# A change to a kernel

A Trainium2 kernel in raw Bass. Each change is traced through the code before it is run; then its result is given, and at the end why.

## The inputs

From the reference program:

~~~python
D_MODEL = 1024
BATCH = 1
SEQ = 256
DEPTH = 1
CHUNK = 64
D_MIX = D_MODEL
GM_GROUPS = 8
GM_GROUP_DIM = 64
GM_WIDTH = GM_GROUPS * GM_GROUP_DIM
GM_BLOCK = 128
DN_HEADS = 4
DN_HEAD_DIM = 128
DN_WIDTH = DN_HEADS * DN_HEAD_DIM
DN_CONV = 4
D_IN = 2 * GM_WIDTH + 4 * DN_WIDTH + 2 * DN_HEADS
D_FF = 2816
EPS = 1e-6
DEPTH_2 = 2
HEAD_DIM = 64
FOX_HEADS = 8
FOX_WIDTH = FOX_HEADS * HEAD_DIM
POOL_GROUPS = 4
POOL_WINDOWS = (2, 4, 8, 16)
POOL_WIDTH = D_MODEL - FOX_WIDTH
POOL_GROUP_DIM = POOL_WIDTH // POOL_GROUPS
Q_BLOCK = 128
IN_COLS = 4 * FOX_WIDTH + FOX_HEADS + POOL_WIDTH
SPLITS = (FOX_WIDTH, 2 * FOX_WIDTH, 3 * FOX_WIDTH, 4 * FOX_WIDTH, 4 * FOX_WIDTH + FOX_HEADS)
RWKV_HEADS = D_MODEL // HEAD_DIM
DECAY_LORA = 64
AAA_LORA = 64
MV_LORA = 32
GATE_LORA = 160
D_FF_2 = -(-(8 * D_MODEL) // (3 * 256)) * 256
RMS_EPS = 1e-6
GN_EPS = 64e-5
N_EVEN = (DEPTH_2 + 1) // 2
N_ODD = DEPTH_2 // 2
_drawn_inputs = setup_inputs
def setup_inputs(seed=0):
    out = dict(first_inputs(seed))
    for name, value in second_inputs(seed + 1).items():
        if name != "x":
            out[name + "_2"] = value
    return out
def setup_inputs(seed=0):
    import zlib
    import numpy as np
    out = dict(_drawn_inputs(seed))
    spreads = {}
    factors = {'gm_ln_b': 6.432,
     'hy_q_gain_2': 4.054,
     'hy_k_gain_2': 4.273,
     'rw_k_k_2': 6.054,
     'rw_ln_b_2': 6.831}
    for name, (base, spread) in spreads.items():
        noise = np.random.default_rng([zlib.crc32(name.encode()), seed]).standard_normal(out[name].shape)
        drawn = base * np.exp(spread * noise) if base else spread * noise
        out[name] = __import__('jax').numpy.asarray(drawn.astype(out[name].dtype))
    for name, factor in factors.items():
        out[name] = (out[name] * factor).astype(out[name].dtype)
    return out
~~~

## The kernel

This version passes the check below. Parts that the changes do not touch are left out, as marked.

~~~python
import itertools
from contextlib import ExitStack
import numpy as np
import concourse.bass as bass
from concourse import mybir
P = 128
TOK = 256
TT = TOK // P
D = 1024
KT = D // P
FF = 2816
GROUPS = FF // 256
CHUNK_COLS = 2048
RAW = 3
# ... lines 15 to 81 left out
    same = (i // 64) == (j // 64)
# ... lines 83 to 107 left out
    cols, at = [], {}
    n = 0
    for name, m in parts.items():
        at[name] = n
# ... lines 112 to 150 left out
def build(nc, stream, consts, vectors, x_in, rows, kept_x, out):
    names = stream_plan(STAGES)
    CH = {name: c for c, name in enumerate(names)}
# ... lines 154 to 158 left out
    USE = {c: place for place, c in enumerate(use_order)}
    SLOT = {c: c % SPLIT for c in range(NCH)}
# ... lines 161 to 167 left out
    with ctx:
# ... lines 169 to 172 left out
        raw = sb("raw", [P, RAW, CHUNK_COLS])
# ... lines 174 to 185 left out
        with ExitStack() as below:
            f_both = below.enter_context(nc.sbuf_tensor("f_both", [P, 2, KT, TOK], F32R))
            f_hi, f_lo = f_both[:, 0, :, :], f_both[:, 1, :, :]
            below.enter_context(nc.sbuf_tensor("below_keys", [P, KT * TOK], F32))
            key_hi = below.enter_context(nc.sbuf_tensor("key_hi", [P, KT, TOK], F32R))
            key_lo = below.enter_context(nc.sbuf_tensor("key_lo", [P, KT, TOK], F32R))
            below.enter_context(nc.sbuf_tensor("between", [P, H_AT - 5 * KT * TOK], F32))
# ... lines 193 to 196 left out
        psum = ctx.enter_context(nc.psum_tensor("psum", [P, 8, 512], F32))
        def const(name, n=P):
            return con[:, CONST_AT[name]:CONST_AT[name] + n]
# ... lines 200 to 217 left out
        S = {}
        def s(name):
            if name not in S:
                S[name] = sem(name)
            return S[name]
        raw_loaded = [sem(f"raw_loaded{i}") for i in range(RAW)]
# ... lines 224 to 228 left out
        high_made, low_made, chunk_used = S["high_made"], S["low_made"], S["chunk_used"]
# ... lines 230 to 241 left out
        def high(eng, c, i=None):
            loaded, slot = 16 * (c // RAW + 1), SLOT[c]
            used = max((USE[b] + 1 for b in range(c) if SLOT[b] == slot and b not in PLAIN), default=0)
            eng.wait_ge(raw_loaded[c % RAW], loaded if i is None else loaded + 32 * i)
            if used > 0:
                eng.wait_ge(chunk_used, used if i is None else used + 6 * i)
            if names[c] == FOX_NARROW:
                nc.scalar.activation(eight_columns(whi[:, slot, :]), eight_columns(raw[:, c % RAW, :]), ACT.Copy).then_inc(high_made, 1)
            else:
                nc.scalar.activation(whi[:, slot, :], raw[:, c % RAW, :], ACT.Copy).then_inc(high_made, 1)
# ... lines 252 to 282 left out
        def ffn_columns(slot, banks, wait=None):
# ... lines 284 to 289 left out
        def columns_out(slot, bank, hi=hhi, lo=hlo, halves=(0, 1), wait=None):
# ... lines 291 to 301 left out
        def tokens_out(slot, bank, hi=hhi, lo=hlo, n=256, halves=(0, 1), order=range(KT), wait=None, between=None):
# ... lines 303 to 326 left out
        HALVES = [(0, 0), (1, 0), (0, 1), (1, 1)]
# ... lines 328 to 343 left out
        def mean_squares(eng, n, stage):
# ... lines 345 to 354 left out
            nc.scalar.activation(stat[:, 2:4], stat[:, 0:2], ACT.Sqrt, bias=stat[:, 63:64]).then_inc(S["rms_root"], 1)
            eng.wait_ge(S["rms_scale"], scale_at[n] + 2)
            nc.scalar.activation(xn[:, 1, :], x[:, 1, :], ACT.Copy, scale=stat[:, 5:6]).then_inc(s("row1_scaled"), 1)
        def scaled_rows(eng, n):
# ... lines 359 to 362 left out
            nc.vector.reciprocal(stat[:, 4:6], stat[:, 2:4]).then_inc(S["rms_scale"], 1)
            eng.wait_ge(S["rms_scale"], scale_at[n] + 2)
            nc.vector.tensor_scalar(xn[:, 0, :], x[:, 0, :], stat[:, 4:5], None, ALU.mult).then_inc(S["rows_scaled"], 1)
        def halves_scalar(eng, n, stage, gain, h=hhi, amid=None):
            base = 4 * (stage - 1)
            def square(i, ready, to):
                m, half = HALVES[i]
                cols = slice(half * 512, half * 512 + 512)
                eng.wait_ge(x_ready, ready + i + 1)
                nc.scalar.activation(junk[:, m, cols], x[:, m, cols], ACT.Square, scale=1.0 / 32,
                                     accum_out=stat[:, to + 4 * m + half:to + 4 * m + half + 1]).then_inc(S["rms_squares"], 1)
            def high_half(half):
                eng.wait_ge(S["turned"], 4 * n + 2 * half + 2)
# ... lines 376 to 378 left out
            def root(count):
                eng.wait_ge(S["rms_scale"], scale_at[n] + count)
                nc.scalar.activation(stat[:, 2:4], stat[:, 0:2], ACT.Sqrt, bias=stat[:, 63:64]).then_inc(S["rms_root"], 1)
            rms = STAGES[stage - 1][0] == "rms"
            first = base - 4 if rms else base
# ... lines 384 to 413 left out
        def halves_vector(eng, n, stage, gain, R):
# ... lines 415 to 420 left out
            def inverse_root(step, squares, at, to):
# ... lines 422 to 425 left out
                nc.vector.reciprocal(stat[:, to:to + 2], stat[:, 2:4]).then_inc(S["rms_scale"], 1)
# ... lines 427 to 459 left out
        def turn_half(eng, n, ready, i):
            m, half = HALVES[i]
# ... lines 462 to 466 left out
        def first_plain_tiles(eng, name, n, h, tiles, spread=None):
# ... lines 468 to 488 left out
        def right_half(eng, c, g, which, i=None, f=0):
            more = lambda v, k: v if i is None else v + k * i
            eng.wait_ge(chunk_used, more(c + 1, 6))
# ... lines 492 to 494 left out
        def pieces_scalar(eng, n, stage, highs):
# ... lines 496 to 523 left out
            else:
                eng.wait_ge(S["x_loaded"], 16)
                for c in range(2):
                    for j in range(4):
# ... lines 528 to 534 left out
                        nc.scalar.activation(whi[:, c, cols], raw[:, c, cols], ACT.Copy).then_inc(s("first_high"), 1)
# ... lines 536 to 541 left out
            nc.scalar.activation(stat[:, 2:4], stat[:, 0:2], ACT.Sqrt, bias=stat[:, 63:64]).then_inc(S["rms_root"], 1)
# ... lines 543 to 546 left out
        def pieces_vector(eng, n, stage, factor):
# ... lines 548 to 572 left out
            else:
                for j in range(4):
                    first_low(1, j)
                eng.wait_ge(chunk_used, CH[("gate", 0, 0)] + 1)
# ... lines 577 to 583 left out
            nc.vector.reciprocal(stat[:, 4:6], stat[:, 2:4]).then_inc(S["rms_scale"], 1)
# ... lines 585 to 614 left out
        def ffn_tensor(eng, f, n, stage):
# ... lines 616 to 618 left out
            def step(kind, c, g, start=False, stop=False, i=None):
                b, slot, more = g % 2, c % SPLIT, lambda v, k: v if i is None else v + k * i
                eng.wait_ge(low_made, more(LOWS[c], 6))
                if kind == "gate":
# ... lines 623 to 626 left out
                    ffn_columns(slot, GATE_BANKS).then_inc(chunk_used, 1)
                if kind == "up":
                    if g:
                        eng.wait_ge(product, GROUPS * f + more(g, 2))
                    ffn_columns(slot, UP_BANKS).then_inc(chunk_used, 1)
                if kind == "down":
# ... lines 633 to 644 left out
                    mm.then_inc(chunk_used, 1)
# ... lines 646 to 668 left out
            mm.then_inc(chunk_used, 1)
# ... lines 670 to 672 left out
            else:
                ffn_columns(1, UP_BANKS, wait=lambda k: eng.wait_ge(s("first_low"), 4 + k // 2 + 1)).then_inc(chunk_used, 1)
# ... lines 675 to 684 left out
        def ffn_scalar(eng, f, highs):
# ... lines 686 to 691 left out
            def act_highs(c, g, i=None):
                more = lambda v, k: v if i is None else v + k * i
                eng.wait_ge(product, GROUPS * f + more(g + 1, 2))
                if g >= 2:
                    eng.wait_ge(chunk_used, more(c, 6))
# ... lines 697 to 732 left out
        def ffn_vector(eng, f, n, next_lows=None):
# ... lines 734 to 736 left out
            def group(c, g, i=None):
                more = lambda v, k: v if i is None else v + k * i
                b = g % 2
                if (f, g) != (0, 0):
                    eng.wait_ge(chunk_used, more(c + 1, 6))
# ... lines 742 to 747 left out
                eng.wait_ge(chunk_used, more(c + 2, 6))
# ... lines 749 to 767 left out
            for piece, (m, half) in enumerate(HALVES):
                if piece == 3:
                    eng.wait_ge(chunk_used, c0 + 33)
# ... lines 771 to 784 left out
        def bank2(b):
            return psum[:, b, :].rearrange("p (a n) -> p a n", a=2)
# ... lines 787 to 793 left out
        def plain_loaded(eng, c):
            eng.wait_ge(raw_loaded[c % RAW], 16 * (c // RAW + 1))
        def plain_columns(slot, bank, h, wait=None, parts=range(4)):
# ... lines 797 to 804 left out
        def plain_tokens(slot, bank, h, wait=None, n=256, parts=range(4), between=None):
# ... lines 806 to 815 left out
        def project(eng, name, form, **kw):
# ... lines 817 to 823 left out
            form(c % RAW if c in PLAIN else SLOT[c], 6 + q % 2, **kw).then_inc(chunk_used, 1)
        def quarter(eng, name, form, part, h):
# ... lines 826 to 831 left out
            if part == 3:
                mm.then_inc(chunk_used, 1)
        def projected(eng, name):
            eng.wait_ge(chunk_used, USE[CH[name]] + 1)
        def read(ins, name):
            return ins.then_inc(bank_read[proj_bank(name)], 1)
        def add_out(eng, kind, j):
# ... lines 839 to 849 left out
            else:
                nc.vector.tensor_tensor(xs, xs, bank2(LAST_BANKS[kind][j - 2]), ALU.add).then_inc(x_ready, 1)
# ... lines 852 to 858 left out
        def pair_tiles(kind, tiles, first, m, last=None):
# ... lines 860 to 874 left out
        def last_out(eng, kind, n, stage, order=range(KT)):
            c = [CH[(kind, 0, j)] for j in range(4)]
            eng.wait_ge(low_made, LOWS[c[2]])
            tokens_out(SLOT[c[2]], LAST_BANKS[kind][0], order=order).then_inc(chunk_used, 1)
# ... lines 879 to 881 left out
            tokens_out(SLOT[c[3]], LAST_BANKS[kind][1], order=order).then_inc(chunk_used, 1)
            turn_piece(eng, n, stage, 2)
        def out_tensor(eng, kind, ready, order, n, stage):
# ... lines 885 to 898 left out
            for j in range(2):
                single_tiles(kind, j, tiles[-2:]).then_inc(chunk_used, 1)
# ... lines 901 to 958 left out
        def mix1_scalar(eng, highs, st):
            n, stage = norm_of[st], STAGES.index(st)
            eng.dma_start(ws, rows["gm_w_s"].rearrange("g i j -> i g j")).then_inc(s("rows_loaded"), 16)
            eng.dma_start(lnp[:, 0, :], rows["gm_ln_g"].partition_broadcast(P)).then_inc(s("rows_loaded"), 16)
            eng.dma_start(lnp[:, 1, :], rows["gm_ln_b"].partition_broadcast(P)).then_inc(s("rows_loaded"), 16)
            eng.dma_start(gbias, rows["gm_bias"]).then_inc(s("rows_loaded"), 16)
            eng.dma_start(dnn, rows["dn_norm"].partition_broadcast(P)).then_inc(s("rows_loaded"), 16)
            eng.dma_start(alog, rows["gates"].partition_broadcast(P)).then_inc(s("rows_loaded"), 16)
# ... lines 967 to 1012 left out
            nc.scalar.activation(k_len, k_sq, ACT.Sqrt).then_inc(s("m1_root"), 1)
# ... lines 1014 to 1049 left out
            nc.scalar.activation(ort, o_sq, ACT.Sqrt).then_inc(s("m1_root"), 1)
# ... lines 1051 to 1055 left out
            for b in range(2):
                eng.wait_ge(s("m1_oturned"), b + 1)
                nc.scalar.activation(hhi[:, 4 + 2 * b:6 + 2 * b, :], bank2(1 + b), ACT.Copy).then_inc(s("m1_yhi"), 1)
# ... lines 1059 to 1145 left out
            steps(nc.vector.tensor_tensor(TTb, blocks8("block_ident"), TTb, ALU.add))
# ... lines 1147 to 1296 left out
        def mix1_tensor(eng, st):
# ... lines 1298 to 1310 left out
            first_plain_tiles(eng, W_IN(6), n, h_first, range(4, KT), spread=5).then_inc(chunk_used, 1)
            gate_rows(range(4, KT)).then_inc(chunk_used, 1)
# ... lines 1313 to 1328 left out
            def split_quarter(j, part, of_tokens):
# ... lines 1330 to 1336 left out
                if part == 3:
                    mm.then_inc(chunk_used, 1)
# ... lines 1339 to 1365 left out
            def square_sums(t0, bank):
                for m in range(2):
                    for h in range(4):
                        for c in (2 * m, 2 * m + 1):
                            at = 8 * m + 2 * h
                            mm = nc.tensor.matmul(psum[rows_of(c, h), bank, at:at + 2], sq[:, t0 + h, c * 64:c * 64 + 64],
                                                  const("ones")[:, 0:2], start=True, stop=True)
                mm.then_inc(s("m1_sums"), 1)
# ... lines 1374 to 1492 left out
            def mixed(m):
                eng.wait_ge(s("m1_ln"), 1)
                for g in range(8):
                    p0 = (g % 2) * 64
                    mm = nc.tensor.matmul(psum[p0:p0 + 64, MIXED_BANK[m], (g // 2) * P:(g // 2) * P + P],
                                          va[:, m, g * 64:g * 64 + 64], wsT[:, g, :], start=True, stop=True)
                mm.then_inc(s("m1_mixed"), 1)
# ... lines 1500 to 1573 left out
        def fox_scalar(eng, highs, st):
            n, stage = norm_of[st], STAGES.index(st)
            eng.dma_start(fin, rows["final_norm"].partition_broadcast(P)).then_inc(s("rows_loaded"), 16)
            eng.dma_start(pw, rows["pool_w"].rearrange("g c d -> c g d")).then_inc(s("rows_loaded"), 16)
            eng.dma_start(f_bias, rows["f_bias"].rearrange("(h a) -> h a", a=1)).then_inc(s("rows_loaded"), 16)
# ... lines 1579 to 1593 left out
            def root(j):
                eng.wait_ge(s("m2_sums"), j + 1)
                for m in range(2):
                    part, eps = slice(8 * j + 4 * m, 8 * j + 4 * m + 4), (eps_q if j < 2 else eps_k) + m
                    nc.scalar.activation(qk_root[:, part], qk_sq[:, part], ACT.Sqrt, scale=1.0 if j < 2 else 1.0 / 64,
                                         bias=stat[:, eps:eps + 1]).then_inc(s("m2_root"), 1)
# ... lines 1600 to 1669 left out
            eng.wait_ge(chunk_used, CH[N(7)] + 1)
# ... lines 1671 to 1676 left out
            for b in range(2):
                eng.wait_ge(s("m2_oturned"), b + 1)
                nc.scalar.activation(hhi[:, 2 * b:2 * b + 2, :], bank2(2 + b), ACT.Copy).then_inc(s("m2_yhi"), 1)
        def fox_vector(eng, st):
# ... lines 1681 to 1684 left out
            nc.vector.reciprocal(stat[:, 50:52], stat[:, 4:6]).then_inc(s("m2_rms"), 1)
# ... lines 1686 to 1714 left out
            for b in range(2):
                eng.wait_ge(s("m2_turned"), b + 4)
                nc.vector.tensor_copy(fqk[:, 4 + 2 * b:6 + 2 * b, :], bank2(2 + b)).then_inc(s("m2_keys"), 1)
# ... lines 1718 to 1737 left out
            def logits(u):
# ... lines 1739 to 1746 left out
                mask = mask.rearrange("p (a b k) -> p a b k", a=1, b=1).broadcast_to((P, 2, per, keys))
# ... lines 1748 to 1759 left out
            for m in range(2):
                eng.wait_ge(s("m2_pv"), 2 if m == 0 else 6)
                steps(nc.vector.reciprocal(frec[:, 8 * m:8 * m + 8], fsum[:, 8 * m:8 * m + 8]))
                y3 = yo[:, m, :].rearrange("p (h d) -> p h d", h=8)
                steps(nc.vector.tensor_tensor(y3, psum[:, 4 + m, :].rearrange("p (h d) -> p h d", h=8),
                                              frec[:, 8 * m:8 * m + 8].rearrange("p (h a) -> p h a", a=1).broadcast_to((P, 8, 64)),
# ... lines 1766 to 1770 left out
            for b in range(2):
                eng.wait_ge(s("m2_yhi"), 2 * b + 2)
                for g in (2 * b, 2 * b + 1):
                    nc.vector.scalar_tensor_tensor(out=hlo[:, 4 + g, :], in0=bank2(b)[:, g % 2, :],
# ... lines 1775 to 1777 left out
            for b in range(2):
                eng.wait_ge(s("m2_yhi"), 5 + b)
                nc.vector.tensor_tensor(hlo[:, 2 * b:2 * b + 2, :], bank2(2 + b), hhi[:, 2 * b:2 * b + 2, :].bitcast(F32),
                                        ALU.subtract).then_inc(s("m2_ylo"), 1)
        def fox_tensor(eng, st):
# ... lines 1783 to 1791 left out
            for k in range(KT):
# ... lines 1793 to 1797 left out
                for m in range(TT):
                    w, t = (slice(None), c % SPLIT, slice(k * 256, k * 256 + 256)), (slice(None), k, slice(m * P, m * P + P))
                    mm = three_passes(bank2(b)[:, m, :], whi[w], wlo[w], hhi[t], hlo[t], False, (k, m) == (0, 0), k == KT - 1, skip=True)
            mm.then_inc(chunk_used, 1)
            forget(range(4, KT)).then_inc(chunk_used, 1)
# ... lines 1803 to 1810 left out
            def quarter_of(j, part):
# ... lines 1812 to 1817 left out
                if part == 3:
                    mm.then_inc(chunk_used, 1)
# ... lines 1820 to 1911 left out
            for b in range(2):
                for g in (2 * b, 2 * b + 1):
                    mm = nc.tensor.matmul(bank2(b)[:, g % 2, :], pw[:, g, :], pooled[:, g, :], start=True, stop=True)
# ... lines 1915 to 1927 left out
        kk = ar[:, 0, :, :]
        rr = ar[:, 1, :, :]
        kx = area(4096, 8, 256)
        sw = area(6144, 8, 256)
        aa = area(8192, 8, 256)
        vt = area(10240, 2, D)
        roots = area(10240, 8, 256)
# ... lines 1935 to 1941 stand in the diff
        bk = [area(at, 2, D) for at in (6144, 14336)]
        bkT = [[bk[1][:, 0, :], bk[1][:, 1, :]], [area(MORE_AT, 1024), area(21504, 1024)]]
        T_half = [area(12288 + 512 * q, 8, 64) for q in range(2)]
        TTr_half = [[area(13312 + 512 * q, 8, 64) for q in range(2)],
# ... lines 1946 to 1948 left out
        AK = [[area(H_AT + 2048 * m + 1024 * q, 8, P) for q in range(2)] for m in range(2)]
        LT_level = [area(20480 + 512 * q, 8, 64) for q in range(2)]
        R_all, U_all = (area(at, 2, 8, 64) for at in (4096, 5120))
        Z, Z_decayed = area(21504, 8, 64), area(22016, 8, 64)
# ... lines 1953 to 1958 stand in the diff
        ln_shift = area(MORE_AT, D)
        ysq = area(12288, 2, D)
        gm_hi, gm_lo = ahi[:, 1, 0, :], alo[:, 1, 0, :]
# ... lines 1962 to 1965 left out
        FIRST_OF = {0: 4, 4: 0, 5: 8}
        RW = lambda j: ("rw", 0, j)
        L0, L1, L2 = (CH.get(("lora", 0, j)) for j in range(3))
# ... lines 1969 to 1973 left out
        state_summed = {0: (1, 2), 1: (4, 5), 2: (8, 9), 3: (12, 13)}
        y_state_summed = {1: 7, 2: 11, 3: 14}
        def at_level(m, n, q):
# ... lines 1977 to 1987 stand in the diff
            else:
                eng.wait_ge(s(name), 7)
                eng.wait_ge(chunk_used, chunk + 1)
        head_rows = lambda h: slice(64 * h, 64 * h + 64)
        sum_bank = lambda c, h: 6 + (h + c) % 2
        def rwkv_scalar(eng, highs, st):
# ... lines 1994 to 1996 left out
            eng.dma_start(kept_x, x[:, :, :].rearrange("p m d -> p (m d)")).then_inc(s("x_kept"), 16)
# ... lines 1998 to 2002 left out
            for b in range(4):
                eng.wait_ge(s("rw_mixed"), 2 * b + 2)
                nc.scalar.activation(key_hi[:, 2 * b:2 * b + 2, :], variant_x[0][:, 2 * b:2 * b + 2, :], ACT.Copy).then_inc(s("rw_sq"), 1)
# ... lines 2006 to 2014 stand in the diff
                made = bank2(proj_bank(name))
                for i in range(2):
                    k = 2 * j + i
                    ins = nc.scalar.activation(roots[:, k, :], made[:, i, :], ACT.Square, scale=V_AT("k_k", k))
                ins.then_inc(s("rw_sq"), 1)
                for i in range(2):
# ... lines 2021 to 2029 stand in the diff
            eng.wait_ge(s("rw_first"), 3)
            nc.scalar.activation(lw[:, 1, :], psum[:, 1, 0:256], ACT.Sigmoid).then_inc(S["rw_lw"], 1)
            nc.scalar.activation(lw[0:96, 2, :], psum[0:96, 1, 256:512], ACT.Sigmoid).then_inc(S["rw_lw"], 1)
# ... lines 2033 to 2035 left out
            for k in range(8):
# ... lines 2037 to 2039 left out
                nc.scalar.activation(sw[:, k, :], bank2(2 + b)[:, k % 2, :], ACT.Sigmoid, bias=V_AT("w0", k)).then_inc(s("rw_sig"), 1)
                nc.scalar.activation(aa[:, k, :], bank2(4 + b)[:, k % 2, :], ACT.Sigmoid, bias=V_AT("a0", k)).then_inc(s("rw_sig"), 1)
            for j in range(4):
                name = RW(j)
                projected(eng, name)
                eng.wait_ge(s("rw_kx"), 4)
                read(nc.scalar.activation(rr[:, 2 * j:2 * j + 2, :], bank2(proj_bank(name)), ACT.Copy), name)
# ... lines 2047 to 2063 left out
            def copy_r(c, heads=(0, 1)):
                r = slice((c % 2) * 64, (c % 2) * 64 + 64)
                for h in heads:
                    eng.wait_ge(s("rw_state_sum"), state_summed[c][h])
                    nc.scalar.activation(R_all[r, h, :, :].rearrange("p t d -> p (t d)"), psum[head_rows(h), sum_bank(c, h), :], ACT.Copy)\
                        .then_inc(s("rw_r"), 1)
            def copy_u(c, heads=(0, 1)):
                r = slice((c % 2) * 64, (c % 2) * 64 + 64)
                for h in heads:
                    eng.wait_ge(s("rw_usum"), 2 * c + h + 1)
                    nc.scalar.activation(U_all[r, h, :, :].rearrange("p t d -> p (t d)"), psum[head_rows(h), 4 + h, :], ACT.Copy)\
                        .then_inc(s("rw_ub"), 1)
            def copy_y(c):
                m, r = c // 2, slice((c % 2) * 64, (c % 2) * 64 + 64)
                eng.wait_ge(s("rw_late_sum"), LATE_SUMS[("y", c)])
                for h in range(2):
                    nc.scalar.activation(Y[r, m, :].rearrange("p (t h d) -> p t h d", t=8, h=2)[:, :, h, :],
                                         psum[head_rows(h), sum_bank(c, h), :].rearrange("p (t d) -> p t d", t=8), ACT.Copy)\
# ... lines 2082 to 2087 left out
            def late_squares(c):
                r = slice((c % 2) * 64, (c % 2) * 64 + 64)
                eng.wait_ge(s("rw_late_sum"), LATE_SUMS[("y", c)])
                for h in range(2):
                    if c == 3 and h:
                        eng.wait_ge(s("rw_y"), 7)
                    nc.scalar.activation(ysq[r, 1, :].rearrange("p (t h d) -> p t h d", t=8, h=2)[:, :, h, :],
                                         psum[head_rows(h), sum_bank(c, h), :].rearrange("p (t d) -> p t d", t=8), ACT.Square)\
                        .then_inc(s("rw_roots"), 1)
            def deviation(w):
                eng.wait_ge(s("rw_moments"), w + 1)
                hs = slice(8 * w, 8 * w + 8)
                nc.scalar.activation(groot[:, hs], gvar[:, hs], ACT.Sqrt, scale=1.0 / 64, bias=stat[:, 59:60])\
# ... lines 2101 to 2105 left out
            def x_back(m):
                eng.wait_ge(s("rw_out"), 2 * m + 2)
                eng.dma_start(x[:, m, :], kept_x[:, m * D:m * D + D]).then_inc(s("x_kept"), 16)
# ... lines 2109 to 2118 left out
            eng.wait_ge(s("x_kept"), 16)
# ... lines 2120 to 2148 left out
            y_high(3)
            x_back(1)
        def rwkv_vector(eng, st):
            n = norm_of[st]
# ... lines 2153 to 2158 stand in the diff
                nc.vector.scalar_tensor_tensor(out=mixed_x(v)[:, k, :], in0=shifted[:, k, :], scalar=vec[:, mu:mu + 1],
                                               in1=ht[:, k, 1:257], op0=ALU.mult, op1=ALU.add).then_inc(s("rw_mixed"), 1)
            for b in range(4):
                eng.wait_ge(S["h_high"], 8 * n + 2 * b + 2)
# ... lines 2163 to 2167 left out
            nc.vector.tensor_copy(stat[:, 6:7], stat[:, 5:6]).then_inc(S["rms_scale"], 1)
            for b in range(4):
                eng.wait_ge(s("rw_sq"), b + 1)
                k = slice(2 * b, 2 * b + 2)
# ... lines 2172 to 2194 stand in the diff
            steps(ins)
            for j in range(4):
                k = slice(2 * j, 2 * j + 2)
                nc.vector.scalar_tensor_tensor(out=kx[:, k, :], in0=rr[:, k, :], scalar=1.0, in1=kx[:, k, :],
                                               op0=ALU.add, op1=ALU.mult).then_inc(s("rw_kx"), 1)
            for k in range(8):
                ins = nc.vector.tensor_tensor_scan(sums[:, k, :], const("restart", TOK), sw[:, k, :], 0.0, ALU.mult, ALU.add)
            steps(ins)
            nc.vector.tensor_tensor(sw, sums, sw, ALU.subtract).then_inc(s("rw_before"), 1)
# ... lines 2204 to 2213 stand in the diff
            for j in range(0, 4):
                eng.wait_ge(bank_read[proj_bank(RW(j))], PROJ[RW(j)] // 2 + 1)
            eng.wait_ge(s("rw_kx"), 4)
            eng.wait_ge(s("rw_mixed"), mixed(5, 7))
# ... lines 2218 to 2227 left out
            def centred_values(j):
                made = bank2(proj_bank(RW(8 + j))).rearrange("p m (h d) -> p m h d", h=4)
                projected(eng, RW(8 + j))
                steps(nc.vector.tensor_reduce(heads_of(vsum, j), made, AX_X, ALU.add))
                for m in range(TT):
                    means = heads_of(vsum, j)[:, m, :].rearrange("p (h a) -> p h a", a=1).broadcast_to((P, 4, 64))
# ... lines 2234 to 2240 left out
            half, below = (slice(None), SLOT[L2], slice(0, D)), (slice(32, 64), SLOT[L2], slice(D, 2 * D))
            nc.vector.tensor_tensor(wlo[half], raw[:, L2 % RAW, 0:D], whi[half].bitcast(F32), ALU.subtract)
            nc.vector.tensor_tensor(whi[below], raw[32:64, L2 % RAW, D:2 * D], whi[below].bitcast(F32), ALU.subtract)\
                .then_inc(low_made, 1)
            centred_values(0)
            over8 = lambda name: const(name, 64).rearrange("p (a n) -> p a n", a=1).broadcast_to((P, 8, 64))
# ... lines 2247 to 2288 left out
            over64 = lambda v: v.rearrange("p (h a) -> p h a", a=1).broadcast_to((P, 8, 64))
# ... lines 2290 to 2298 left out
            def copy_r_right(c):
                r = slice((c % 2) * 64, (c % 2) * 64 + 64)
                eng.wait_ge(s("rw_state_sum"), state_summed[c][1])
                nc.vector.tensor_copy(R_all[r, 1, :, :].rearrange("p t d -> p (t d)"), psum[head_rows(1), sum_bank(c, 1), :])\
                    .then_inc(s("rw_r"), 1)
            def copy_u_right(c):
                r = slice((c % 2) * 64, (c % 2) * 64 + 64)
                eng.wait_ge(s("rw_usum"), 2 * c + 2)
                nc.vector.tensor_copy(U_all[r, 1, :, :].rearrange("p t d -> p (t d)"), psum[head_rows(1), 5, :])\
                    .then_inc(s("rw_ub"), 1)
            def scaled_y(c):
# ... lines 2310 to 2312 left out
                for h in ((0, 1), (1, 0))[c % 2]:
                    eng.wait_ge(s("rw_roots"), 6 if c == 2 or h else 7)
                    nc.vector.tensor_tensor(heads(Y[r, m, :], h), psum[head_rows(h), sum_bank(c, h), :].rearrange("p (t d) -> p t d", t=8),
                                            heads(ln_gain[head_rows(h), :], h), ALU.mult).then_inc(s("rw_y"), 1)
# ... lines 2317 to 2326 left out
            def normed(w):
# ... lines 2328 to 2332 left out
                steps(nc.vector.reciprocal(gscale[:, hs], groot[:, hs]))
# ... lines 2334 to 2337 left out
            def gated(w):
# ... lines 2339 to 2341 left out
                else:
                    eng.wait_ge(chunk_used, USE[L2] + 1)
# ... lines 2344 to 2411 left out
            eng.wait_ge(s("x_kept"), 48)
        def rwkv_tensor(eng, st):
            n = norm_of[st]
            idle_constants(6, 3)
            norm_tensor(eng, n)
            idle_constants(1, 7)
            def first(v, bank, half, c, at, width, stride):
                plain_loaded(eng, c)
# ... lines 2420 to 2432 stand in the diff
                for k in range(KT):
                    made(0)(k)
                    for j in range(2):
                        mm = nc.tensor.matmul(bank2(bank)[:, j, :], raw[:, slot, k * 256 + j * P:k * 256 + j * P + P], h[:, k, :],
                                              start=(k, j) == (0, 0), stop=k == KT - 1, skip_group_check=True)
                return mm
            def split_by_tiles(slot, bank):
                for k in range(KT):
                    eng.wait_ge(s("rw_mixed"), 8 + k // 2 + 1)
                    for j in range(2):
                        w = (slice(None), slot, slice(k * 256 + j * P, k * 256 + j * P + P))
                        mm = three_passes(bank2(bank)[:, j, :], whi[w], wlo[w], key_hi[:, k, :], key_lo[:, k, :], True,
                                          (k, j) == (0, 0), k == KT - 1, skip=True)
                return mm
            for j in range(4):
                if j:
# ... lines 2449 to 2465 stand in the diff
                for k in (2 * b, 2 * b + 1):
                    for base, lo_, hi_ in ((2, 0, 64), (4, 64, 128)):
                        mm = nc.tensor.matmul(bank2(base + b % 2)[:, k % 2, :], raw[lo_:hi_, L1 % RAW, k * P:k * P + P],
                                              lw[lo_:hi_, 0, :], start=True, stop=True)
# ... lines 2470 to 2474 left out
            eng.wait_ge(s("rw_mixed"), mixed(4, 7))
            for part in range(2):
                quarter(eng, RW(0), plain_columns, part, variant_x[0])
            second(2)
            second(3).then_inc(chunk_used, 1)
            for part in (2, 3):
# ... lines 2481 to 2486 stand in the diff
                eng.wait_ge(s("rw_rk"), k + 1)
                for m in range(TT):
                    mm = nc.tensor.matmul(psum[:, 4, 16 * m + 2 * k:16 * m + 2 * k + 2], rk[:, k, m * P:(m + 1) * P],
                                          const("same64")[:, 0:P:64], start=True, stop=True)
                if k == KT - 1:
                    mm.then_inc(s("rw_bonus_sum"), 1)
            project(eng, RW(8), plain_tokens, h=value_x, wait=made(5), between=bonus_sums)
            def values_quarter(j, part):
                c = CH[RW(8 + j)]
                if part == 0:
                    plain_loaded(eng, c)
                    if j == 1:
                        eng.wait_ge(bank_read[proj_bank(RW(9))], PROJ[RW(9)] // 2)
                    else:
                        eng.wait_ge(s("rw_scaled"), j + 1)
                mm = plain_tokens(c % RAW, proj_bank(RW(8 + j)), value_x, parts=(part,))
                if part == 3:
                    mm.then_inc(chunk_used, 1)
# ... lines 2505 to 2559 left out
            def u_from_values(c):
# ... lines 2561 to 2564 left out
                for q in range(2):
                    for k in range(4):
                        for h in range(2):
                            col = (4 * q + k) * P + h * 64
                            mm = nc.tensor.matmul(bank8(sum_bank(c, h))[head_rows(h), 4 * q + k, :], AK[m][q][r, 4 * h + k, 0:64],
# ... lines 2570 to 2573 left out
            def u_from_state(c):
# ... lines 2575 to 2578 left out
                for q in range(2):
                    for k in range(4):
                        for h in range(2):
                            d, t = slice(64 * h, 64 * h + 64), 4 * q + k
                            mm = nc.tensor.matmul(bank8(sum_bank(c, h))[d, t, :], kk[d, t, tok], Z[d, t, :], start=False, stop=True,
# ... lines 2584 to 2586 left out
            def u_solve(c):
# ... lines 2588 to 2595 left out
                for t in range(8):
                    for h in range(2):
                        mm = nc.tensor.matmul(bank8(4 + h)[head_rows(h), t, :], TTr_half[m][t // 4][r, 4 * h + t % 4, :],
# ... lines 2599 to 2601 left out
            def state_and_next_values(c):
# ... lines 2603 to 2610 left out
                for t in range(8):
                    for h in range(2):
# ... lines 2613 to 2615 left out
                        mm = nc.tensor.matmul(bank8(sum_bank(c + 1, h))[head_rows(h), t, :], AK[m_next][t // 4][r_next, 4 * h + t % 4, 0:64],
# ... lines 2617 to 2628 left out
            def y_early(c):
# ... lines 2630 to 2641 left out
                for i, (t, h) in enumerate(same[:2] + [th for pair in zip(other[:6], same[2:]) for th in pair] + other[6:]):
# ... lines 2643 to 2645 left out
                    nc.tensor.matmul(bank8(sum_bank(c, h))[head_rows(h), t, :], AK[m][t // 4][r, 4 * h + t % 4, 64:128],
                                     vt[r, m, col:col + 64], start=c == 0 and t == 0, stop=False, skip_group_check=True)
            def y_late(c):
                m, r = c // 2, slice((c % 2) * 64, (c % 2) * 64 + 64)
                eng.wait_ge(s("rw_ub"), 2 * c + 2)
                for t in range(8):
                    for h in range(2):
                        q, e = t // 4, 4 * h + t % 4
                        mm = nc.tensor.matmul(bank8(sum_bank(c, h))[head_rows(h), t, :], LR[m][q][r, e, 64:128], U_all[r, h, t, :], start=False,
                                              stop=True, skip_group_check=True)
                mm.then_inc(s("rw_late_sum"), 1)
            eng.wait_ge(s("rw_root"), 4)
            eng.wait_ge(s("rw_scaled"), 2)
            for q in range(2):
                scores(0, 0, q)
            values_quarter(1, 2)
            values_quarter(1, 3)
            level_x(0, 0, (0,))
            scores(0, 1, 0)
# ... lines 2665 to 2716 left out
            def gates(w):
# ... lines 2718 to 2732 left out
                nc.tensor.matmul(o, gt[:, tok], whi[at_tail], start=False, stop=True)\
                    .then_inc(s("rw_late_sum") if w < 3 else chunk_used, 1)
# ... lines 2735 to 2769 left out
            out_tiles(3).then_inc(chunk_used, 2)
            last_out(eng, "rw_o", n + 1, STAGES.index(st) + 1)
        def rwkv_pool(eng, low):
            eng.wait_ge(s("rw_scaled"), 1)
            def level_mask(m, n):
                over8 = const(f"half{LEVELS[n]}", 64).rearrange("p (a n) -> p a n", a=1).broadcast_to((P, 8, 64))
# ... lines 2776 to 2780 left out
            def to_tokens(m, i_):
                pcb = pc[:, :, 2 * m:2 * m + 2].rearrange("p k (c a) -> p k c a", a=1).broadcast_to((P, 8, 2, 64))
# ... lines 2783 to 2785 left out
            def decayed(c):
                eng.wait_ge(s("rw_z"), c)
                nc.gpsimd.tensor_tensor(Z_decayed, Z, pc[:, :, c:c + 1].broadcast_to((P, 8, 64)), ALU.mult)\
                    .then_inc(s("rw_zdecayed"), 1)
            def second_whole(q):
                ident = const("half_ident", 64).rearrange("p (a n) -> p a n", a=1).broadcast_to((P, 8, 64))
# ... lines 2792 to 2822 left out
        def _(sp):
# ... lines 2824 to 2826 left out
            sp.dma_start(raw[:, 0, 0:1024], stream[0][:, 0:1024]).then_inc(s("raw_left"), 16)
            sp.dma_start(raw[:, 0, 1024:CHUNK_COLS], stream[0][:, 1024:CHUNK_COLS]).then_inc(raw_loaded[0], 16)
            for c in range(1, RAW):
                sp.dma_start(raw[:, c, :], stream[c]).then_inc(raw_loaded[c], 16)
            sp.dma_start(con[:, P:], consts[:, P:]).then_inc(s("masks_loaded"), 16)
            def load(c):
                if c - RAW in PLAIN:
                    sp.wait_ge(chunk_used, USE[c - RAW] + 1)
                else:
                    sp.wait_ge(low_made, LOWS[c - RAW])
                if names[c] == ("rw_o", 0, 2):
                    sp.wait_ge(s("rw_bkturned"), 6)
                    sp.dma_start(ln_gain[:, :], rows["ln_w"].partition_broadcast(P)).then_inc(s("rows_loaded"), 16)
                    sp.dma_start(ln_shift, rows["ln_b"].partition_broadcast(P)).then_inc(s("rows_loaded"), 16)
                    sp.wait_ge(s("rw_late_sum"), LATE_SUMS[("y", 2)])
                sp.dma_start(raw[:, c % RAW, :], stream[c]).then_inc(raw_loaded[c % RAW], 16)
            def load_ffn(c0):
                for c in range(c0, c0 + 3):
                    if c >= RAW:
                        load(c)
                with sp.Fori(0, GROUPS - 1) as i:
                    for r in range(3):
                        sp.wait_ge(low_made, LOWS[c0 + r] + 3 * i)
                        sp.dma_start(raw[:, (c0 + r) % RAW, :],
                                     stream[bass.ds(3 * i + (c0 + 3 + r), 1), :, :].rearrange("a p n -> p (a n)"))\
                            .then_inc(raw_loaded[(c0 + r) % RAW], 16)
# ... lines 2853 to 2866 left out
        def _(pool):
            def low(c, i=None):
                slot = SLOT[c]
                pool.wait_ge(high_made, LOWS[c] - 2 if i is None else LOWS[c] - 2 + 3 * i)
                if names[c] == ("rw", 0, 6):
                    pool.wait_ge(s("rw_mixed"), 12)
# ... lines 2873 to 2951 left out
def kernel(**inputs):
# ... lines 2953 to 2957 left out
    rows = {"gm_w_s": a["gm_w_s"][0], "gm_ln_g": a["gm_ln_g"][0], "gm_ln_b": a["gm_ln_b"][0],
# ... lines 2959 to 2962 left out
    rows = {k: np.ascontiguousarray(v) for k, v in rows.items()}
# ... lines 2964 to 2971 left out
~~~

## The check

Each version is built for the chip and then run in the instruction-level simulator with its race detector on. The run must end, and the outputs must be finite and agree with the reference within bounds. A version can fail by a data race, a semaphore race, a deadlock, NaN or inf, wrong values, a read of memory that it has not written, or a refusal by the build. The simulator fills memory that was never written with NaN and refuses most reads of bytes that still belong to an earlier tile.

## Change 1, to the kernel above

~~~diff
--- before.py
+++ after.py
@@ -1935,7 +1935,7 @@
         shifted = area(12288, 8, 256)
         variant_x = [area(H_AT + KT * TOK * i, KT, TOK) for i in range(2)]
         value_x = x[:, :, :].rearrange("p m (k t) -> p (m k) t", t=TOK)
-        mixed_x = lambda v: value_x if v == 5 else variant_x[v % 2]
+        mixed_x = lambda v: value_x if v in (3, 5) else variant_x[v % 2]
         ht = area(16384, 8, 257)
         sums = area(18440, 8, 256)
         rk = shifted
@@ -1953,6 +1953,7 @@
         s3m = area(22528, 512)
         pc = s3m[:, 0:32].rearrange("p (k c) -> p k c", k=8)
         bonus = s3m[:, 32:64]
+        of_head = s3m[:, 256:384]
         vsum, vbonus, gvar, groot, gscale = (s3m[:, 64 + 32 * k:96 + 32 * k] for k in range(5))
         Y = x
         bv = area(8192, 2, D)
@@ -1977,11 +1978,14 @@
             return 10 * m + 2 * n + q
         def mixed(v, k):
             return 8 * v + k + 1 + (4 if v else 0)
-        def variant_used(eng, v):
-            if 1 <= v < 4:
-                eng.wait_ge(s("rw_first"), v)
-            else:
-                eng.wait_ge(chunk_used, USE[CH[RW(FIRST_OF[v] + 3)]] + 1)
+        def home_free(eng, v):
+            if v == 2:
+                eng.wait_ge(chunk_used, USE[CH[RW(4)]] + 1)
+                eng.wait_ge(s("rw_mixed"), 12)
+            if v == 3:
+                eng.wait_ge(s("x_kept"), 16)
+            if v >= 4:
+                eng.wait_ge(s("rw_first"), v - 2)
         def counted(eng, name, k, chunk):
             if k < 4:
                 eng.wait_ge(s(name), 2 * k)
@@ -2006,9 +2010,6 @@
                 if b == 0:
                     highs.upto(CH[RW(6)])
             highs.upto(CH[RW(7)])
-            def root(b):
-                eng.wait_ge(s("rw_sums"), b + 1)
-                nc.scalar.activation(roots[:, 2 * b:2 * b + 2, :], bank2(b), ACT.Sqrt).then_inc(s("rw_root"), 1)
             for j in range(4):
                 name = RW(4 + j)
                 projected(eng, name)
@@ -2021,9 +2022,8 @@
                     k = 2 * j + i
                     nc.scalar.activation(kk[:, k, :], made[:, i, :], ACT.Copy, scale=V_AT("k_k", k)).then_inc(s("rw_kk"), 1)
                 read(nc.scalar.activation(kx[:, 2 * j:2 * j + 2, :], made, ACT.Copy), name)
-                if j:
-                    root(j - 1)
-            root(3)
+            eng.wait_ge(s("rw_sums"), 1)
+            nc.scalar.activation(roots[:, 0:2, :], bank2(2), ACT.Sqrt).then_inc(s("rw_root"), 1)
             eng.wait_ge(s("rw_first"), 2)
             nc.scalar.activation(lw[0:64, 0, :], psum[0:64, 0, 0:256], ACT.Tanh).then_inc(s("rw_lw"), 1)
             nc.scalar.activation(lw[64:128, 0, :], psum[64:128, 0, 256:512], ACT.Copy).then_inc(s("rw_lw"), 1)
@@ -2153,6 +2153,8 @@
             steps = Steps(eng, "dve_step")
             scaled_rows(eng, n)
             nc.vector.memset(lw[:, 2, :], 0.0)
+            for h in range(2):
+                steps(nc.vector.tensor_copy(of_head[:, 64 * h:64 * h + 64], const("block_ident", 32)[:, 16 * h:16 * h + 1].broadcast_to((P, 64))))
             steps(nc.vector.memset(ht[:, :, 0:1], 0.0))
             def mix_tile(v, k):
                 mu = VEC_AT["mu"] + 8 * VARIANTS[v] + k
@@ -2172,23 +2174,14 @@
                 nc.vector.tensor_tensor(key_lo[:, k, :], variant_x[0][:, k, :], key_hi[:, k, :].bitcast(F32), ALU.subtract)\
                     .then_inc(s("rw_mixed"), 1)
             def mix_variant(v):
-                if v >= 2:
-                    variant_used(eng, v - 2)
+                home_free(eng, v)
                 for k in range(8):
                     mix_tile(v, k)
-            def unit_kk(b):
-                eng.wait_ge(s("rw_root"), b + 1)
-                k = slice(2 * b, 2 * b + 2)
-                eng.wait_ge(s("rw_kk"), 2 * b + 2)
-                steps(nc.vector.tensor_scalar(roots[:, k, :], roots[:, k, :], 1e-12, None, ALU.max))
-                steps(nc.vector.reciprocal(roots[:, k, :], roots[:, k, :]))
-                steps(nc.vector.tensor_tensor(kk[:, k, :], kk[:, k, :], roots[:, k, :], ALU.mult))
-            mix_variant(1)
-            unit_kk(0)
-            for v in (2, 3, 4):
+            for v in range(1, 5):
                 mix_variant(v)
-            for b in range(1, 4):
-                unit_kk(b)
+            eng.wait_ge(s("rw_root"), 1)
+            steps(nc.vector.tensor_scalar(roots[:, 0:2, :], roots[:, 0:2, :], 1e-12, None, ALU.max))
+            nc.vector.reciprocal(roots[:, 0:2, :], roots[:, 0:2, :]).then_inc(s("rw_unit"), 1)
             eng.wait_ge(s("rw_sig"), 16)
             for k in range(8):
                 ins = nc.vector.tensor_scalar(rr[:, k, :], aa[:, k, :], 1.0, V_AT("k_a", k), ALU.subtract, ALU.mult)
@@ -2204,10 +2197,12 @@
             eng.wait_ge(S["rw_lw"], 6)
             nc.vector.tensor_tensor(gm_lo, lw[:, 1, :], gm_hi.bitcast(F32), ALU.subtract).then_inc(s("rw_lwlo"), 1)
             nc.vector.tensor_tensor(gt[64:96], lw[64:96, 2, :], gt[64:96].bitcast(F32), ALU.subtract).then_inc(S["rw_lwlo"], 1)
+            eng.wait_ge(s("rw_sums"), 2)
+            eng.wait_ge(s("rw_kk"), 8)
+            steps(nc.vector.tensor_tensor(kk, kk, psum[:, 2:6, :].rearrange("p b (a n) -> p (b a) n", a=2), ALU.mult))
             steps(nc.vector.tensor_tensor(aa, aa, kk, ALU.mult))
             eng.wait_ge(s("rw_exp"), 1)
             nc.vector.scalar_tensor_tensor(out=kk, in0=kk, scalar=-1.0, in1=sw, op0=ALU.mult, op1=ALU.mult).then_inc(s("rw_before"), 1)
-            eng.wait_ge(s("x_kept"), 16)
             mix_variant(5)
             eng.wait_ge(s("rw_exp"), 2)
             steps(nc.vector.tensor_tensor(aa, aa, sw, ALU.mult))
@@ -2420,13 +2415,32 @@
                 for k in range(KT):
                     eng.wait_ge(s("rw_mixed"), mixed(v, k))
                     mm = nc.tensor.matmul(psum[0:width, bank, half * 256:half * 256 + 256],
-                                          raw[:, c % RAW, at + k * stride:at + k * stride + width], variant_x[v % 2][:, k, :],
+                                          raw[:, c % RAW, at + k * stride:at + k * stride + width], mixed_x(v)[:, k, :],
                                           start=k == 0, stop=k == KT - 1)
                 return mm
-            def square_sums(b):
-                eng.wait_ge(s("rw_sq"), 4 + b + 1)
-                nc.tensor.matmul(psum[:, b, :], const("same64"), roots[:, 2 * b:2 * b + 2, :], start=True, stop=True)\
-                    .then_inc(s("rw_sums"), 1)
+            def first_pair():
+                plain_loaded(eng, L0)
+                for k in range(KT):
+                    for v, h in ((1, 0), (2, 1)):
+                        eng.wait_ge(s("rw_mixed"), mixed(v, k))
+                        mm = nc.tensor.matmul(psum[head_rows(h), 0, h * 256:h * 256 + 256], raw[:, L0 % RAW, k * 256 + 64 * h:k * 256 + 64 * h + 64],
+                                              variant_x[v % 2][:, k, :], start=k == 0, stop=k == KT - 1)
+                return mm
+            def square_sums():
+                eng.wait_ge(s("rw_sq"), 8)
+                for half in range(2):
+                    for g in range(4):
+                        mm = nc.tensor.matmul(psum[32 * g:32 * g + 32, 2, half * 256:half * 256 + 256], const("same64")[:, 0:P:4],
+                                              roots[:, 4 * half + g, :], start=True, stop=True)
+                mm.then_inc(s("rw_sums"), 1)
+            def spread_units():
+                eng.wait_ge(s("rw_unit"), 1)
+                eng.wait_ge(s("rw_sig"), 16)
+                for half in range(2):
+                    for g in range(4):
+                        rows, k = slice(32 * g, 32 * g + 32), 4 * half + g
+                        mm = nc.tensor.matmul(bank2(2 + k // 2)[:, k % 2, :], of_head[rows], roots[rows, half, :], start=True, stop=True)
+                mm.then_inc(s("rw_sums"), 1)
             def made(v):
                 return lambda k: eng.wait_ge(s("rw_mixed"), mixed(v, k))
             def by_tiles(slot, bank, h):
@@ -2449,17 +2463,12 @@
                     project(eng, RW(4 + j), split_by_tiles)
                 else:
                     project(eng, RW(4), by_tiles, h=variant_x[0])
-                if j:
-                    square_sums(j - 1)
-            eng.wait_ge(s("rw_root"), 1)
-            first(1, 0, 0, L0, 0, P, 256).then_inc(s("rw_first"), 1)
-            square_sums(3)
-            first(2, 0, 1, L0, 0, P, 256).then_inc(s("rw_first"), 1)
-            eng.wait_ge(s("rw_root"), 2)
+            first_pair().then_inc(s("rw_first"), 2)
+            square_sums()
             first(3, 1, 0, L0, P, P, 256).then_inc(chunk_used, 1)
             first(3, 1, 1, L1, D, 96, 96).then_inc(s("rw_first"), 1)
             eng.wait_ge(s("rw_lw"), 2)
-            eng.wait_ge(s("rw_root"), 4)
+            eng.wait_ge(s("rw_root"), 1)
             def second(b):
                 if b >= 2:
                     eng.wait_ge(s("rw_sig"), 4 * (b - 1))
@@ -2481,6 +2490,8 @@
                 quarter(eng, RW(0), plain_columns, part, variant_x[0])
             for j in range(1, 4):
                 project(eng, RW(j), plain_columns, h=variant_x[0])
+                if j == 1:
+                    spread_units()
             def bonus_sums(half, k):
                 if half == 0:
                     return
~~~

### Trace

1. The hunks in the diff's order.
   - `mixed_x` sends v=3 to `x`, as well as v=5.
   - `of_head = s3m[:, 256:384]` is a new name.
   - `home_free` replaces `variant_used`. It touches `chunk_used`, `rw_mixed`, `x_kept` and `rw_first`.
   - Scalar: four `root(b)` calls on banks 0 to 3 become one Sqrt of bank 2 into `roots[:, 0:2, :]`, with one `rw_root` increment.
   - Vector: two copies fill `of_head`. `unit_kk` goes. A max and a reciprocal on `roots[:, 0:2, :]` raise `rw_unit`. `kk` is multiplied by psum banks 2 to 5 after `rw_sums` 2. The `x_kept` wait moves to v=3.
   - Tensor: `first` reads `mixed_x(v)`. `first_pair` (bank 0), packed `square_sums` (bank 2) and `spread_units` (banks 2 to 5) are new. The `rw_root` waits of 1, 2 and 4 in this part become a single wait of 1.

2. Does v=3 in `x` overwrite live data? `home_free(3)` waits for `x_kept` 16, the full completion of the DMA into `kept_x`. v=5 writes `x` again after `rw_first` 3, which rises at the end of the L1 matmul of `first(3, ...)`. The later `x_back` reloads from `kept_x`. This closes.

3. Is `variant_x[0]` free for v=2? Its v=0 readers are `by_tiles` of RW(4), the Scalar copy to `key_hi`, and the Vector subtract to `key_lo`. RW(5) to RW(7) read `key_hi` and `key_lo`. `chunk_used` at `USE[RW(4)] + 1` covers the matmul. `rw_mixed` 12 is 8 mixes plus 4 subtracts, and each subtract follows its `rw_sq`. v=4 waits for `rw_first` 2, raised at the end of `first_pair`. v=1 has a home apart. This closes.

4. `mixed(v, k)` still counts correctly: v=1 gives 13 to 20, v=2 gives 21 to 28, v=3 29 to 36, v=4 37 to 44, v=5 45 to 52. The Vector order remains 0 to 5.

5. `first_pair`: at h=0 the output is partitions 0 to 63, columns 0 to 255, with weights `k*256` to `k*256+63`. At h=1 it is partitions 64 to 127, columns 256 to 511, with weights `k*256+64` to `k*256+127`. The Scalar reads are exactly `psum[0:64, 0, 0:256]` and `psum[64:128, 0, 256:512]`. Do the interleaved groups clear each other? The Trainium skill's PSUM page makes the zero region bank × written quadrants, so quadrants 0 and 1 are apart from 2 and 3. The values hold.

6. `square_sums`: `same64[:, 0:P:4]` has 32 columns. Column i is 4i, so i below 16 sums head 0 and the others head 1. For half 1, g=3 the output is partitions 96 to 127, columns 256 to 511, tile 7. Each group is one matmul, so a later start clears only bits. It waits for `rw_sq` 8, four high copies plus four tile pairs. Scalar then reads `bank2(2)` after `rw_sums` 1. The `roots[:, 0:2]` overwrite follows the matmul reads. This closes.

7. `of_head`: `const("block_ident", 32)[:, 16*h]` is one at partitions equal to 16h modulo 32. Row 32g+16h holds head h's root of tile 4*half+g, and the copy places a one in columns 64h to 64h+63. The product spreads each head's reciprocal over its 64 rows. The named pieces of `s3m` end at 64+32*5=224, below 256, so they do not overlap it. Whether an omitted name does is not printed.

8. `spread_units` waits for `rw_sig` 16, so the Sigmoid reads of banks 2 to 5 are done. The outputs for k=0 and k=1 both go to bank 2, with operands at partitions 0 to 31 and then 32 to 63. These are different row tiles. No wait or other bank separates them. The PSUM page says that row tiles may not write one bank at the same time, and the tensor page says that such matmuls run together. On the chip this can be a `PSUM_COLLISION`. The existing `second` gives rows 0 to 63 banks 2 and 3 and rows 64 to 127 banks 4 and 5. Whether the simulator's checks look at two matmuls of one queue this way cannot be settled from the printed lines. It stays a possible bank conflict.

9. The Vector multiply `kk * psum[:, 2:6, :]` has one PSUM input and one SBUF input, shape 8 by 256, after `rw_sums` 2 and `rw_kk` 8. It is legal.
   - Is there a cycle between this wait and Tensor? `spread_units` follows `project(RW(1))`. RW(0) needs v=4, made earlier on Vector.
   - The RW(0) bank read needs `rw_kx` 4, which Vector raises before its wait for `rw_sums` 2. No cycle here.
   - v=4's wait for `rw_first` 2 needs only v=1 and v=2. v=5's wait for 3 needs v=3. No cycle there either.

10. Removed increments against remaining waits. `rw_root` used to be raised by `root(0)`, `root(1)`, `root(2)` and `root(3)`, to 4. The single line left is `nc.scalar.activation(roots[:, 0:2, :], bank2(2), ACT.Sqrt).then_inc(s("rw_root"), 1)`, so it ends at 1. The Vector wait is now 1, and the Tensor wait before `second` is now 1. Is there another reader?

11. After `y_late`, in `rwkv_tensor`, the kernel has `eng.wait_ge(s("rw_root"), 4)` followed by `eng.wait_ge(s("rw_scaled"), 2)` and the first `scores(0, 0, q)`. No hunk touches it, since the last hunk ends near `bonus_sums`. Before the change this wait was already met. Now the value is 1 and the wait asks for 4.

12. Could something else raise `rw_root` by 3? The printed Scalar increments go to `rw_r`, `rw_ub`, `rw_roots` (a different name), `rms_root` and the like. The increment of `deviation` is left out. It waits for `rw_moments`, which come from y and so after the scores, too late to free this wait. No printed line before the scores supplies the missing three.

13. Consequence: Tensor stops before `scores(0, 0, 0)`. Consequence aside, the state sums, y and output never come, while Scalar and Vector wait for what follows. The run cannot end.

14. Ranking. The unmet wait for `rw_root` 4 is met on every schedule, given the printed increments. The row-tile write into one bank comes earlier in time, but its detection is uncertain. Values, homes and the other counts close. The forecast is a hang in the RWKV stage at the Tensor wait for `rw_root` 4.

Verdict before the run: it deadlocks (chance of passing: 6 in 100).

### Result

The version failed with a data race.

~~~text
PsumBankConflict: PSUM bank conflict (core 0): PE WRITE(psum) and the earlier PE WRITE(psum) both use PSUM bank 2, partitions 0-31, and nothing orders them: the earlier instruction is PE instruction #5041 and engine PE is only synchronized with PE instructions through #5016. PSUM collision: two Tensor Engine matmuls from different row tiles (stationary operands at SBUF partitions 0 and 32, tiling mode 32x128) write the same PSUM bank quadrant (partitions 0-127 and 0-127) without ordering. The PE array runs different row tiles of one tiling mode concurrently; on trn2 this is NRT error 1004 (PSUM_COLLISION) at 4 or more fp32 columns per matmul and silently wrong sums at 1-2 columns.
Prior Instruction I-7561 :  PE Matmult wait:S[rw_sig]>=16 out=[dt.float32@psum_set+1024:[[4096, 128], [1, 256]]] in=[dt.float32@arena_set+10240:[[30208, 32], [1, 256]], dt.float32@arena_set+22784:[[30208, 32], [1, 128]]] start_tensor_calc=True stop_tensor_calc=True tile_size=(32, 128) tile_position=(0, 0) 
Current Instruction I-7562 :  PE Matmult out=[dt.float32@psum_set+1280:[[4096, 128], [1, 256]]] in=[dt.float32@arena_set+976896:[[30208, 32], [1, 256]], dt.float32@arena_set+989440:[[30208, 32], [1, 128]]] start_tensor_calc=True stop_tensor_calc=True tile_size=(32, 128) tile_position=(32, 0) 
~~~

## Trying a fix

Step 8 found it: I-7561 and I-7562 are `spread_units` tiles 0 and 1, row tiles 0 and 32, both in bank 2. Each row tile needs its own bank, and the multiply must follow. Step 11's stale `rw_root` wait of 4 is mended too.

~~~diff
--- before.py
+++ after.py
@@ -2200,5 +2200,7 @@
             eng.wait_ge(s("rw_sums"), 2)
             eng.wait_ge(s("rw_kk"), 8)
-            steps(nc.vector.tensor_tensor(kk, kk, psum[:, 2:6, :].rearrange("p b (a n) -> p (b a) n", a=2), ALU.mult))
+            for part in range(2):
+                tiles = slice(4 * part, 4 * part + 4)
+                steps(nc.vector.tensor_tensor(kk[:, tiles, :], kk[:, tiles, :], psum[:, 2:6, 256 * part:256 * part + 256], ALU.mult))
             steps(nc.vector.tensor_tensor(aa, aa, kk, ALU.mult))
             eng.wait_ge(s("rw_exp"), 1)
@@ -2439,6 +2441,6 @@
                 for half in range(2):
                     for g in range(4):
-                        rows, k = slice(32 * g, 32 * g + 32), 4 * half + g
-                        mm = nc.tensor.matmul(bank2(2 + k // 2)[:, k % 2, :], of_head[rows], roots[rows, half, :], start=True, stop=True)
+                        rows = slice(32 * g, 32 * g + 32)
+                        mm = nc.tensor.matmul(bank2(2 + g)[:, half, :], of_head[rows], roots[rows, half, :], start=True, stop=True)
                 mm.then_inc(s("rw_sums"), 1)
             def made(v):
@@ -2666,5 +2668,5 @@
                                               stop=True, skip_group_check=True)
                 mm.then_inc(s("rw_late_sum"), 1)
-            eng.wait_ge(s("rw_root"), 4)
+            eng.wait_ge(s("rw_root"), 1)
             eng.wait_ge(s("rw_scaled"), 2)
             for q in range(2):
~~~

Row tile `g` now writes only bank `2 + g`, so two matmuls in one bank share a row tile and keep queue order. Tile `4 * half + g` lies in bank `2 + g`, column half `half`, which the two multiplies read. The `rw_root` wait of 1 matches its single increment. The remaining risk is a left-out reader of `rw_root`, a left-out user of `of_head`'s bytes, or an unseen layout of `block_ident`. A pass is likelier than not. Chance of passing: 80 in 100.

The patched version passed the check.

The pass confirms that one bank per row tile removes the conflict, and the run now ends with agreeing values; the patched version was not run on a chip. The patch cures the fault and adds no wait between the matmuls. It gives up the single `kk` multiply for two. A bank of its own for each row tile is not the only cure: a wait that orders the two writes would also keep them apart. The `rw_root` hunk was not tested alone. That wait could also be deleted, since Tensor already waits for 1 before `second`.

## Why change 1 failed

The Trainium skill's PSUM page decides the case: two TensorE writes from different row tiles may not be in one bank and quadrant at once, and software must keep them apart. By that page the two unordered matmuls of `spread_units` can raise `PSUM_COLLISION` on trn2, with error 1004 at 4 or more fp32 columns, here 256.

Before the change, `square_sums(b)` used all of `const("same64")` with whole tiles of `roots`, so its matmuls had no separate row tiles.

The wait for `rw_root` 4 is a second fault on the printed lines: a wait for at least a count never ends when the increments before it cannot reach that count.

The trace in hindsight. Step 14 went wrong, after step 8. Step 8 had the exact pair and the rule, then left it as "a possible bank conflict" because detection was in doubt. The check counts a PSUM bank conflict as a data race, and the pair has no wait on any schedule. Step 14 itself placed it earlier in time than the wait for `rw_root` 4, yet ranked the hang first. `spread_units` precedes `scores(0, 0, q)` in Tensor's program, and its own waits can be met: step 9 found no cycle, and the run reached its second matmul.

Steps 10 to 13 hold on the printed lines, but no run shows the hang: the failing version stopped earlier, and the patched version lowers the wait to 1. Step 7 asserts where `block_ident` holds ones, though its definition is left out; the patched version keeps that line, and its values agree with the reference.

To carry over. When small matmuls are packed by operand partitions, list row tile against output bank and quadrant for every two matmuls that no wait orders, next to each other or not: two different row tiles of one tiling mode in one bank and quadrant are a fault by themselves. Rank it by its place in the program against any hang found later on.
